# A change to a kernel

A Trainium2 kernel in Tile. Each change is traced through the code before it is run; then its result is given, and at the end why.

## The inputs

From the reference program:

~~~python
D_MODEL = 1024
BATCH = 1
SEQ = 512
DEPTH = 2
D_MIX = D_MODEL
D_FF = int(math.ceil(8 * D_MODEL / 3 / 256)) * 256
EPS = 1e-6
S5_W = D_MIX // 4
S5_GROUP = 16
S5_G = S5_W // S5_GROUP
S5_P = 64
HG_W = D_MIX // 4
HG_HEADS = 4
HG_DK = HG_W // HG_HEADS
HG_DV = HG_W // HG_HEADS
HG_CHUNK = 64
NSA_W = D_MIX - S5_W - HG_W
NSA_DH = 64
NSA_H = NSA_W // NSA_DH
NSA_G = 2
NSA_R = NSA_H // NSA_G
CMP_LEN = 32
CMP_STRIDE = 16
CMP_RATIO = CMP_LEN // CMP_STRIDE
SLC_LEN = 64
SLC_RATIO = SLC_LEN // CMP_STRIDE
N_SEL = 16
WIN = 512
Q_BLOCK = 128
FORCE_BONUS = 1e4
NEG_INF = -1e30
TINY = 1e-30
REL_BUCKETS = 32
REL_MAX_DIST = 1024
KV_W = NSA_G * NSA_DH
D_IN = S5_W + 4 * HG_W + NSA_W + 6 * KV_W + 3 * NSA_H
kernel_name = 'hymba_s5_hgrn2_nsa_macaron'
~~~

The reference program's inputs, by name, type and shape:

~~~text
x: float32 [1, 512, 1024]
ffn1_norm: float32 [2, 1024]
ffn1_w_gate: float32 [2, 1024, 2816]
ffn1_w_up: float32 [2, 1024, 2816]
ffn1_w_down: float32 [2, 2816, 1024]
mix_norm: float32 [2, 1024]
w_in: float32 [2, 1024, 2584]
w_out: float32 [2, 1024, 1024]
s5_lambda_re: float32 [2, 16, 64]
s5_lambda_im: float32 [2, 16, 64]
s5_log_dt: float32 [2, 16]
s5_b_re: float32 [2, 16, 64, 16]
s5_b_im: float32 [2, 16, 64, 16]
s5_c_re: float32 [2, 16, 16, 64]
s5_c_im: float32 [2, 16, 16, 64]
s5_d: float32 [2, 16, 16]
s5_w_glu: float32 [2, 256, 256]
hgrn_lb_logits: float32 [2, 256]
hgrn_norm: float32 [2, 64]
nsa_cmp_pos_k: float32 [2, 32, 64]
nsa_cmp_w1_k: float32 [2, 2048, 64]
nsa_cmp_w2_k: float32 [2, 64, 64]
nsa_cmp_pos_v: float32 [2, 32, 64]
nsa_cmp_w1_v: float32 [2, 2048, 64]
nsa_cmp_w2_v: float32 [2, 64, 64]
rel_bias: float32 [32, 8]
ffn2_norm: float32 [2, 1024]
ffn2_w_gate: float32 [2, 1024, 2816]
ffn2_w_up: float32 [2, 1024, 2816]
ffn2_w_down: float32 [2, 2816, 1024]
final_norm: float32 [1024]
~~~

## The kernel

This version passes the check below. Parts that the changes do not touch are left out, as marked.

~~~python
import math
from contextlib import ExitStack
import numpy as np
import concourse.bass as bass
import concourse.tile as tile
from concourse import mybir
from concourse.masks import make_identity
F32 = mybir.dt.float32
F32R = mybir.dt.float32r
I32 = mybir.dt.int32
U8 = mybir.dt.uint8
AF = mybir.ActivationFunctionType
OP = mybir.AluOpType
PSUM = bass.MemoryType.PSUM
DRAM = bass.MemoryType.DRAM
L, DM, FF, DEPTH = 512, 1024, 2816, 2
KT, FT = DM // 128, FF // 128
FH = FT // 2
# ... lines 19 to 22 left out
def drain(gen):
    while True:
        try:
            next(gen)
        except StopIteration as e:
            return e.value
class Weave:
    def __init__(self):
        self.live, self.now = [], 0.0
    def add(self, gen, weight=1.0):
        self.live.append([self.now, len(self.live), weight, gen])
    def run(self, until=None):
        while self.live:
# ... lines 36 to 39 left out
            except StopIteration:
                self.live.remove(e)
                if e[3] is until:
                    return
class Trunk:
    def __init__(self, ctx, tc, A):
        self.ctx, self.tc, self.nc, self.A = ctx, tc, tc.nc, A
        E = ctx.enter_context
        self.res = E(tc.tile_pool(name="res", bufs=1))
        self.wp = E(tc.tile_pool(name="wp", bufs=3))
        self.sm = E(tc.tile_pool(name="sm", bufs=8))
        self.pp = E(tc.tile_pool(name="pp", bufs=1, space=PSUM))
        self.dr = E(tc.tile_pool(name="dr", bufs=1, space=DRAM))
    LAG = (3, 4)
    DW = 3.0
    def pmt(self, shape=(128, 512), name="pm", tag="pv"):
        return self.pp.tile(list(shape), F32, tag=tag, name=name, bufs={"pd": 2, "pS": 2, "pT": 1, "po": 1, "pv": 2}[tag])
    def t2(self, shape=(128, 512), dt=F32, name="t2"):
        return self.mp.tile(list(shape), dt, tag="t2", name=name)
    def s(self, shape, name="s", dt=F32, bufs=None):
        return self.sm.tile(list(shape), dt, tag="s%d" % int(np.prod(shape[1:])), name=name, bufs=bufs)
    def rsqrt(self, v, n):
# ... lines 62 to 66 left out
        for _ in range(3):
# ... lines 68 to 70 left out
            y2 = self.s([128, n], "rsy")
            nc.vector.scalar_tensor_tensor(y2[:], t[:], 1.5, y, op0=OP.add, op1=OP.mult)
            y = y2[:]
        return y2
    def consts(self):
        nc, A, res = self.nc, self.A, self.res
# ... lines 77 to 90 stand in the diff
        self.hgn = res.tile([128, DEPTH], F32, name="hgn")
        nc.gpsimd.dma_start(self.hgn[:], A["hgn"])
        self.s5d = res.tile([128, DEPTH, 2], F32, name="s5d")
        nc.gpsimd.dma_start(self.s5d[:], A["s5d"])
        self.cmpb = res.tile([64, DEPTH, 2], F32, name="cmpb")
        self.cw2 = res.tile([64, DEPTH, 2, 64], F32, name="cw2")
        nc.gpsimd.dma_start(self.cw2[:], A["cw2"])
        self.r8 = res.tile([128, DEPTH, 16], F32, name="r8")
        self.ext = self.dr.tile([8, 640], F32, name="ext")
        self.tbl = self.dr.tile([8, 128, L], F32, name="tbl")
        self.sp = [self.dr.tile([5, 2, 128, 1024], F32, name="sp%d" % l) for l in range(DEPTH)]
# ... lines 102 to 117 stand in the diff
        for i in range(4):
            nc.tensor.matmul(ps[:, i:i + 1], self.acc[:, i * 128:(i + 1) * 128], self.ones[:, 0:1],
                             start=True, stop=True)
# ... lines 121 to 136 stand in the diff
        nc.vector.tensor_tensor(lo[:, :n], w[:, :n], h[:, :n].bitcast(F32), op=OP.subtract)
        return h, lo
    def mm3(self, ps, wh, wl, xh, xl, first, last):
        nc = self.nc
# ... lines 141 to 157 stand in the diff
        with self.tc.tile_pool(name="fp%d" % fi, bufs=1) as fp:
# ... lines 159 to 169 stand in the diff
                    nc.vector.tensor_tensor(hb[:, 1, f], t2[:], hb[:, 0, f].bitcast(F32), op=OP.subtract)
                    side = self.advance(side, 5.0)
                if a == 1:
                    self.norm_start()
                for m in range(KT):
                    ps = self.pmt(name="pd", tag="pd")
                    f0 = 0
                    for c in DCH:
                        h, lo = self.wload(A["dn"][fi, a, m][:, f0 * 128:(f0 + c) * 128], c * 128)
                        for j in range(c):
                            sl = slice(j * 128, (j + 1) * 128)
                            f = f0 + j
                            self.mm3(ps[:], h[:, sl], lo[:, sl], hb[:, 0, f], hb[:, 1, f], f == 0, f == FH - 1)
                        f0 += c
                    t = fp.tile([128, L], F32, tag="ft", name="ft", bufs=3)
                    nc.vector.tensor_tensor(t[:], ps[:], r05[:], op=OP.mult)
                    nc.vector.tensor_tensor(self.x[:, m], self.x[:, m], t[:], op=OP.add)
                    if a == 1:
                        self.norm_x(m, gi_next)
            self.advance(side, 1e9)
        self.norm_end()
    def advance(self, side, budget):
        while side is not None and budget > 0:
            try:
                budget -= next(side)
            except StopIteration:
                side = None
        return side
    def params(self):
        with self.tc.tile_pool(name="pp", bufs=1) as pool:
            yield from self.params_small(pool)
            for j in range(DEPTH):
                yield from self.params_layer(j, pool)
                yield from self.cmp_bias(j, pool)
                if j == 0:
                    yield from self.bias_line(pool)
    def bias_line(self, pool):
        nc, A = self.nc, self.A
        oh = pool.tile([32, L], F32, name="oh", tag="oh")
        rel = pool.tile([32, 8], F32, name="rel", tag="rel")
        nc.gpsimd.dma_start(oh[:], A["onehot"])
        nc.gpsimd.dma_start(rel[:], A["rel"])
        ps = self.pmt(name="pbl")
        nc.tensor.matmul(ps[:8], rel[:], oh[:], start=True, stop=True)
        e = pool.tile([8, 640], F32, name="extsb", tag="extsb")
# ... lines 215 to 221 stand in the diff
        nc.gpsimd.dma_start(flip[:], A["flip"])
        d = self.ext[:]
        for h in range(8):
            t = pool.tile([128, L], F32, name="tb", tag="pl_xt")
            nc.gpsimd.dma_start(t[:], bass.AP(tensor=d.tensor, offset=d.offset + h * 640, ap=[[1, 128], [1, L]]))
            ps = self.pmt(name="ptb")
            nc.tensor.matmul(ps[:], flip[:], t[:], start=True, stop=True)
            t = pool.tile([128, L], F32, name="tb2", tag="pl_AB")
            nc.scalar.copy(t[:], ps[:])
# ... lines 231 to 234 left out
        def T(nm, dt=F32):
# ... lines 236 to 252 left out
    def params_small(self, pool):
        nc, A = self.nc, self.A
        v = nc.vector
        n = DEPTH * 16
        def T(nm, w=n):
# ... lines 258 to 268 left out
        v.tensor_tensor(arg[:, n:n + 2], lbl[:, 0], mx[:], op=OP.subtract)
        v.tensor_tensor(arg[:, n + 2:n + 4], lbl[:, 1], mx[:], op=OP.subtract)
        e = self.exp_small(pool, arg[:], n + 4, "xs")
# ... lines 272 to 278 left out
        v.tensor_tensor(self.hgp[:, 0, 0], g0[:], g0[:], op=OP.subtract)
        v.tensor_tensor(self.hgp[:, 1, 0], g1[:], g0[:], op=OP.subtract)
# ... lines 281 to 292 left out
        for _ in range(7):
# ... lines 294 to 330 left out
        gr, gi = T("gr"), T("gi")
# ... lines 332 to 340 left out
        def cmul(o, a, b):
# ... lines 342 to 344 left out
            def V(tl):
# ... lines 346 to 353 left out
        P = [pool.tile([128, n, 9], F32, name="P%d" % j, tag="P%d" % j) for j in range(2)]
# ... lines 355 to 376 left out
        for _ in range(3):
# ... lines 378 to 380 left out
    def params_layer(self, l, pool):
        nc, A = self.nc, self.A
        v = nc.vector
        q = self.s5small
        G = slice(l * 16, (l + 1) * 16)
# ... lines 386 to 423 left out
        gr, gi = q["gr"][:, G], q["gi"][:, G]
# ... lines 425 to 446 left out
                v.tensor_copy(RV[j][:, :, s], q["P"][j][:, G, 7 - s])
        yield 1.5
        R = T("R", [128, 16, 16])
# ... lines 450 to 457 left out
        for b in range(4):
# ... lines 459 to 462 left out
            pr = self.pmt(name="pr")
# ... lines 464 to 489 left out
        nc, A = self.nc, self.A
# ... lines 491 to 513 left out
    def s5_half(self, l, hf, u, U):
# ... lines 515 to 536 left out
        M = self.t2(name="M5")
# ... lines 538 to 553 left out
        for g in range(8):
            o = slice((g % 4) * 128, (g % 4 + 1) * 128)
# ... lines 556 to 558 left out
        nc.scalar.copy(ysb[:].rearrange("p g c -> p (g c)"), pY[:])
        yield 3.6
        d = self.dr.tile([128, L], F32, tag="s5y", name="s5y", bufs=2)
# ... lines 562 to 565 left out
        return self.gelu2(y[:], 128, L)
    def gelu2(self, y, p, n):
# ... lines 568 to 574 left out
        nc.scalar.activation(t_, t_, AF.Tanh, scale=GC)
# ... lines 576 to 578 left out
    def s5_glu(self, l, y2):
# ... lines 580 to 583 left out
        for m in range(2):
            ps = self.pmt(name="pglu")
# ... lines 586 to 588 left out
            nc.scalar.activation(t[:], ps[:], AF.Tanh, scale=0.25)
# ... lines 590 to 592 left out
            y = self.y[m] = [self.t2(dt=F32R, name="y") for _ in range(2)]
            hi, lo = [a[:].rearrange("p (c s) -> p c s", s=8) for a in y]
            nc.scalar.activation(hi, tn, AF.Copy, scale=0.25)
            v.scalar_tensor_tensor(lo, tn, 0.25, hi.bitcast(F32), op0=OP.mult, op1=OP.subtract)
    def silu_ps(self, ps, name):
        nc = self.nc
        h = self.t2(name=name + "h")
        nc.vector.scalar_tensor_tensor(h[:], ps[:], 0.5, self.rbc[:], op0=OP.mult, op1=OP.mult)
        t = self.t2(name=name)
        nc.scalar.activation(t[:], h[:], AF.Tanh)
        nc.vector.scalar_tensor_tensor(t[:], t[:], 1.0, h[:], op0=OP.add, op1=OP.mult)
        return t
    def hg_f(self, l, pr, ps):
# ... lines 606 to 608 left out
        v.tensor_tensor(z[:], ps[:], self.rbc[:], op=OP.mult)
        v.tensor_scalar(z[:], z[:], -80.0, None, op0=OP.max)
        e = self.t2(name="he")
        nc.scalar.activation(e[:], z[:], AF.Exp, scale=-1.0)
        v.tensor_scalar(z[:], e[:], 1.0, None, op0=OP.add)
        sg = self.t2(name="hs")
        v.reciprocal(sg[:], z[:])
        lb, om = self.hgp[:, l, 0, pr:pr + 1], self.hgp[:, l, 1, pr:pr + 1]
        v.scalar_tensor_tensor(e[:], e[:], om, sg[:], op0=OP.mult, op1=OP.mult)
        v.tensor_scalar(sg[:], sg[:], om, lb, op0=OP.mult, op1=OP.add)
        v.tensor_scalar(sg[:], sg[:], TINY, 1.0, op0=OP.max, op1=OP.min)
        return sg, e
# ... lines 621 to 658 stand in the diff
                nb = L // (2 * m)
                tv = tot[:, :2 * nb].rearrange("p (b two) -> p b two", two=2)
                Qn, Kn = self.t2(name="hQ"), self.t2(name="hK")
                Qv, Kv, Qo, Ko = [a[:].rearrange("p (b two m) -> p b two m", two=2, m=m) for a in (Q, K, Qn, Kn)]
                qb, kb = (slice(0, nb), slice(0, nb)) if lev < 7 else (slice(1, 2), slice(0, 1))
                w = qb.stop - qb.start
                v.tensor_tensor(Qo[:, qb, 1], Qv[:, qb, 1], tv[:, qb, 0:1].to_broadcast([128, w, m]), op=OP.mult)
                v.tensor_tensor(Ko[:, kb, 0], Kv[:, kb, 0], tv[:, kb, 1:2].to_broadcast([128, w, m]), op=OP.mult)
                nc.scalar.copy(Qo[:, qb, 0], Qv[:, qb, 0])
                nc.scalar.copy(Ko[:, kb, 1], Kv[:, kb, 1])
                if lev < 7:
                    t2_ = self.t2(name="htot")
                    v.tensor_tensor(t2_[:, :nb], tv[:, :, 0], tv[:, :, 1], op=OP.mult)
# ... lines 672 to 698 stand in the diff
        nc.scalar.activation(sq[:], po[:], AF.Square)
        yield 4.4
        pn = self.pmt(name="phn", tag=tag)
        for i in range(4):
            nc.tensor.matmul(pn[:, 2 * i:2 * i + 2], sq[:, i * 128:(i + 1) * 128], self.hsel[:], start=True, stop=True)
        ms = self.s([128, 8], "hms")
# ... lines 705 to 708 left out
        v.tensor_copy(rx[:], rs[:, :, None].to_broadcast([128, 8, 64]))
        pb = self.pmt(name="phb", tag=tag)
        for i in range(4):
            nc.tensor.matmul(pb[:, i * 128:(i + 1) * 128],
                             rx[:, 2 * i:2 * i + 2].rearrange("p a b -> p (a b)"), self.idn[:], start=True, stop=True)
        v.scalar_tensor_tensor(g[:], g[:], self.hgn[:, l:l + 1], pb[:], op0=OP.mult, op1=OP.mult)
        v.tensor_tensor(g[:], ho[:], g[:], op=OP.mult)
        self.y[2 + pr] = self.split(g[:])
    def split(self, a):
        hi, lo = (self.t2(dt=F32R, name="y") for _ in range(2))
        self.nc.scalar.copy(hi[:], a)
        self.nc.vector.tensor_tensor(lo[:], a, hi[:].bitcast(F32), op=OP.subtract)
        return hi, lo
    def cmp_in(self, ps):
        nc = self.nc
        kk = self.mp.tile([128, 2, L], F32, tag="kk", name="kk", bufs=1)
        for g in range(2):
            r = slice(64 * g, 64 * g + 64)
            nc.vector.tensor_tensor(kk[0:64, g], ps[r], self.rbc[r], op=OP.mult)
        nc.scalar.copy(kk[64:128, :, 0:L - 1], kk[0:64, :, 1:L])
        return kk
    def cmp_hidden(self, l, kv, kk):
        nc = self.nc
        w1 = [self.t2([128, 4, 128], name="cw1") for _ in range(2)]
        for j in range(2):
            nc.sync.dma_start(w1[j][:], self.A["cw1"][l, kv][:, 4 * j:4 * j + 4])
        ps = self.pmt([128, 2, 32], name="pch")
        for j in range(8):
            nc.tensor.matmul(ps[:], w1[j // 4][:, j % 4], kk[:, :, 2 * j:2 * j + 497:16], start=j == 0, stop=j == 7)
        hi = self.s([64, 2, 32], "chi", bufs=2)
        nc.scalar.copy(hi[:], ps[64:128])
        y = self.s([64, 2, 32], "cy", bufs=2)
# ... lines 741 to 745 left out
    def cmp_k(self, l, h2):
        nc = self.nc
        ps = self.pmt(name="pck")
        nc.tensor.matmul(ps[:64, :64], self.cw2[:, l, 0], h2[:64, 0:64], start=True, stop=True)
        kc = self.mp.tile([128, 64], F32, tag="kc", name="kc", bufs=1)
# ... lines 751 to 753 left out
    def cmp_v(self, l, h2):
        nc = self.nc
        out = []
        for g in range(2):
            r4 = self.s([64, 4, 32], "r4", bufs=2)
            nc.vector.tensor_copy(r4[:], h2[:64, None, 32 * g:32 * g + 32].to_broadcast([64, 4, 32]))
            ps = self.pmt(name="pcv")
            nc.tensor.matmul(ps[:, :64], r4[:].rearrange("p a b -> p (a b)"), self.cw2[:, l, 1], start=True, stop=True)
            vc = self.mp.tile([128, 2, 128], F32, tag="vc", name="vc", bufs=2)
# ... lines 763 to 783 left out
    def nsa_q(self, ps):
# ... lines 785 to 788 left out
        for e in range(2):
            r = slice(64 * e, 64 * e + 64)
            o = slice(64 - 64 * e, 128 - 64 * e)
            q = self.t2(dt=F32R, name="q")
            nc.scalar.copy(q[r], z[r])
            nc.vector.tensor_tensor(q[o], z[r], q[r].bitcast(F32), op=OP.subtract)
            out.append(q)
        return out
    def nsa_gates(self, ps):
        nc = self.nc
        z = self.t2(name="zg")
        nc.vector.tensor_tensor(z[:24], ps[:24], self.rbc[:24], op=OP.mult)
        nc.vector.tensor_scalar(z[:24], z[:24], -80.0, None, op0=OP.max)
        p = self.pmt(name="pgt")
        for i in range(4):
            nc.tensor.transpose(p[:, i * 24:(i + 1) * 24], z[:24, i * 128:(i + 1) * 128], self.idn[:24, :24])
        g = self.mp.tile([128, 4, 24], F32, tag="gates", name="gates", bufs=1)
        gf = g[:].rearrange("p a b -> p (a b)")
        nc.scalar.activation(gf, p[:, :96], AF.Exp, scale=-1.0)
# ... lines 808 to 814 left out
    def nsa_cmp(self, g, T, Q, kc, gates):
# ... lines 816 to 818 left out
        def weights(i):
            n = 8 * i + 7
            ps = self.pmt(name="psc", tag="pS")
            Pt = self.mp.tile([128, 4, 32], F32, tag="pc", name="pc", bufs=2)
            P = Pt[:]
            v.memset(P, 0.0)
            mx, sm_ = self.s([128, 4], "cmx"), self.s([128, 4], "csm")
            for r in range(4):
                nc.tensor.matmul(ps[:, r * 32:r * 32 + n], Q[r][:, i * 128:(i + 1) * 128].bitcast(F32),
                                 kc[:, g * 32:g * 32 + n], start=True, stop=True)
            for r in range(4):
                tb = T[r][:, 415 - 128 * i:415 - 128 * i + 16 * (n - 1) + 1:16]
                v.tensor_tensor_reduce(P[:, r, :n], ps[:, r * 32:r * 32 + n], tb, 1.0, -1e29, OP.add, OP.max,
                                       mx[:, r:r + 1])
            v.tensor_scalar(mx[:], mx[:], -1.0, None, op0=OP.mult)
            for r in range(4):
                nc.scalar.activation(P[:, r, :n], P[:, r, :n], AF.Exp, bias=mx[:, r:r + 1], accum_out=sm_[:, r:r + 1])
# ... lines 836 to 839 left out
            v.tensor_tensor(P, P, w[:, :, None].to_broadcast([128, 4, 32]), op=OP.mult)
            return P
        def turn(i, P):
            pt = self.pmt(name="pct", tag="pT")
            nc.tensor.transpose(pt[:, :128], P.rearrange("p r c -> p (r c)"), self.idn[:])
            nc.scalar.copy(PT[:, i * 128:(i + 1) * 128], pt[:, :128])
# ... lines 846 to 850 left out
                turn(i - 1, prev)
                yield 0.1
            prev = cur
        return PT
    def nsa(self, st):
        nc = self.nc
# ... lines 857 to 863 stand in the diff
            T[g] = [self.bias_tile(4 * g + r) for r in range(4)]
            pcT[g] = yield from self.nsa_cmp(g, T[g], st["kq", g][1], st["kc"], gates)
        def scores(g, hp, e, i):
            h = 4 * g + 2 * hp + e
            KS, Q = st["kq", g]
            q, tb = Q[2 * hp + e], T[g][2 * hp + e]
            n = 128 * (i + 1)
            nm = max(n, 256)
            qs = slice(i * 128, (i + 1) * 128)
            mx, sm_ = self.s([128, 2], "mx"), self.s([128, 2], "smx")
            P = []
            for b in range(2):
                kh, kl = KS[b]
                ps = self.pmt(name="psS", tag="pS")
                nc.tensor.matmul(ps[:, :nm], q[:, qs], kh[:, :nm], start=True, stop=False)
                nc.tensor.matmul(ps[:, :nm], q[:, qs], kl[:, :nm], start=False, stop=True)
                p = self.t2(name="P")
                v.tensor_tensor_reduce(p[:, :n], ps[:, :n], tb[:, L - n:], 1.0, -1e29, OP.add, OP.max,
                                       mx[:, b:b + 1])
                P.append(p)
            v.tensor_scalar(mx[:], mx[:], -1.0, None, op0=OP.mult)
            for b in range(2):
                nc.scalar.activation(P[b][:, :n], P[b][:, :n], AF.Exp, bias=mx[:, b:b + 1],
# ... lines 887 to 890 left out
            for b in range(2):
                v.tensor_scalar(P[b][:, :n], P[b][:, :n], sm_[:, b:b + 1], None, op0=OP.mult)
            return P
        def turn(g, hp, e, i, P):
            R = []
            n = 128 * (i + 1)
            for b in range(2):
                pt = self.pmt(name="ppt", tag=("pT", "pv")[b])
                for j in range(i + 1):
                    nc.tensor.transpose(pt[:, j * 128:(j + 1) * 128], P[b][:, j * 128:(j + 1) * 128], self.idn[:])
                PT = self.t2(name="PT")
# ... lines 902 to 918 stand in the diff
        lt, lm = self.LAG
        yield from start(0)
        nxt = start(1)
        for k in range(n + lm):
            if 8 <= k < 16:
                for _ in range(1 if k < 15 else 99):
                    yield next(nxt, 0.01)
            if k < n:
                P[k] = scores(*units[k])
                yield 0.3 + 0.2 * units[k][3]
# ... lines 929 to 937 stand in the diff
        nc = self.nc
        W = [self.wload(self.A["wtok"][l, c0, j], 1024) for j in range(2)]
        V = [self.t2([128, 2, 256], name=name) for _ in range(2)]
        class VV:
            def __getitem__(s_, k):
                return V[k[1] // 2][k[0], k[1] % 2, k[2]]
        for i in range(4):
            ps = self.pmt(name="pd", tag="pd")
            for k in range(KT):
                h, lo = W[k // 4]
                sl = slice((k % 4) * 256, (k % 4 + 1) * 256)
                ts = slice(i * 128, (i + 1) * 128)
                xh, xl = self.xs[:, 0, k, ts], self.xs[:, 1, k, ts]
                nc.tensor.matmul(ps[:, :256], xh, h[:, sl], start=k == 0, stop=False)
                nc.tensor.matmul(ps[:, :256], xl, h[:, sl], start=False, stop=False)
                nc.tensor.matmul(ps[:, :256], xh, lo[:, sl], start=False, stop=k == KT - 1)
                if k % 4 == 3:
                    yield 1.3
            nc.vector.tensor_scalar(V[i // 2][:, i % 2], ps[:, :256], self.rcol[:, i:i + 1], None, op0=OP.mult)
        return VV()
    def mixer(self, l, gi_next):
        nc, A = self.nc, self.A
        with self.tc.tile_pool(name="mp%d" % l, bufs=46) as mp:
            self.mp = mp
            self.y = [None] * KT
            W = Weave()
# ... lines 964 to 970 stand in the diff
            def nsa_qk(g):
                KS = self.nsa_k((yield from win(10 + 3 * g)))
                Qa = self.nsa_q((yield from win(11 + 3 * g)))
                Qb = self.nsa_q((yield from win(12 + 3 * g)))
                return KS, Qa + Qb
            done, us, st = [], [], {}
            def s5():
                y2 = []
                for hf in range(2):
                    y2.append((yield from self.s5_half(l, hf, *us[hf])))
                yield from self.s5_glu(l, y2)
                mixed()
            def hg(pr, h):
                yield from self.hg_pair(l, pr, *h, st["VI"])
                mixed()
            def mixed():
                done.append(1)
                if len(done) == 3:
                    W.add(self.wout(l, 0, range(4)), 0.5)
            def fill():
                while "g0" not in st or len(done) < 3:
                    yield 1.0
                yield from self.wout(l, 1, (4, 5))
            def dense():
                for hf in range(2):
                    us.append(self.s5_in(l, hf, (yield from win(hf))))
                W.add(s5(), 1.0)
                h = yield from hg_inputs(1)
                W.add(hg(1, h), 1.0)
                kk = self.cmp_in((yield from win(8)))
                st["kc"] = self.cmp_k(l, (yield from self.cmp_hidden(l, 0, kk)))
                kk = self.cmp_in((yield from win(9)))
                st["vc"] = self.cmp_v(l, (yield from self.cmp_hidden(l, 1, kk)))
                st["gates"] = self.nsa_gates((yield from self.dense_x(A["wgt"][l], 24)))
                st["VN"] = yield from self.dense_tok(l, 1, "vn")
                st["kq", 0] = yield from nsa_qk(0)
                W.add(self.nsa(st), 1.0)
                W.add(fill(), 0.5)
                st["kq", 1] = yield from nsa_qk(1)
            h = drain(hg_inputs(0))
            st["VI"] = drain(self.dense_tok(l, 0, "vi"))
            W.add(hg(0, h), 1.0)
            W.add(dense(), self.DW)
            W.run()
            self.norm_start()
            drain(self.wout(l, 2, (6, 7), gi_next))
        self.norm_end()
    def wout(self, l, part, cs, gi_next=None):
        nc = self.nc
        n = len(cs)
        for m in range(KT):
            h, lo = self.wload(self.A["wo"][l, m][:, cs[0] * 128:(cs[0] + n) * 128], n * 128)
            ps = self.pmt(name="pd", tag="pd")
            for j, c in enumerate(cs):
                sl = slice(j * 128, (j + 1) * 128)
                self.mm3(ps[:], h[:, sl], lo[:, sl], self.y[c][0][:], self.y[c][1][:], j == 0, j == n - 1)
            nc.vector.tensor_tensor(self.x[:, m], self.x[:, m], ps[:], op=OP.add)
            if part == 2:
                self.norm_x(m, gi_next)
# ... lines 1030 to 1050 stand in the diff
def _bucket(dist):
    n = np.maximum(dist, 0)
    nf = np.maximum(n, 16).astype(np.float32)
    large = 16 + (np.log(nf / np.float32(16)) / np.float32(math.log(64.0)) * np.float32(16)).astype(np.int32)
    return np.where(n < 16, n, np.minimum(large, 31))
def _layout(inp):
    a = {k: np.asarray(v) for k, v in inp.items()}
    r = {}
    c = np.ascontiguousarray
    def tiles(w, m):
        K, M = w.shape
        return w.reshape(K // 128, 128, M // m, m).transpose(2, 1, 0, 3)
    def cols(v):
        return v.reshape(-1, 128).T
    r["x"] = c(a["x"][0].T.reshape(KT, 128, L).transpose(1, 0, 2))
    r["gains"] = c(np.stack([cols(v) for v in (a["ffn1_norm"][0], a["ffn1_norm"][1], a["mix_norm"][0], a["mix_norm"][1],
                                               a["ffn2_norm"][0], a["ffn2_norm"][1], a["final_norm"])], 1))
    gu, dn = [], []
    for l in range(DEPTH):
        for f in ("ffn1", "ffn2"):
            gu.append(np.stack([tiles(a[f + "_w_gate"][l], 128), tiles(a[f + "_w_up"][l], 128)], 1))
            w = a[f + "_w_down"][l]
            dn.append(np.stack([tiles(w[h * FH * 128:(h + 1) * FH * 128], 128) for h in range(2)]))
    r["gu"] = c(np.stack(gu).reshape(4, FT, 2, 128, 1024))
    r["dn"] = c(np.stack(dn).reshape(4, 2, KT, 128, FH * 128))
    U, HQ, HF, HI, HG, NQ, KV, GT = 0, 256, 512, 768, 1024, 1280, 1792, 2560
    ar = np.arange
    def kvc(j, g):
        return KV + j * 128 + g * 64 + ar(64)
    order = [U + ar(128), U + 128 + ar(128)]
    for p in range(2):
        order += [HQ + p * 128 + ar(128), HF + p * 128 + ar(128), HG + p * 128 + ar(128)]
    order += [KV + ar(128), KV + 128 + ar(128)]
    for g in range(2):
        order += [np.concatenate([kvc(2, g), kvc(4, g)]), NQ + g * 256 + ar(128), NQ + g * 256 + 128 + ar(128)]
    order = np.concatenate(order)
    tok = np.concatenate([HI + ar(256)] + [np.concatenate([kvc(3, g), kvc(5, g)]) for g in range(2)])
    r["win"] = c(np.stack([tiles(a["w_in"][l][:, order], 128) for l in range(DEPTH)]).reshape(DEPTH, 16, 128, 1024))
    r["wgt"] = c(np.stack([tiles(a["w_in"][l][:, GT:], 24) for l in range(DEPTH)]).reshape(DEPTH, 128, 192))
    wt = np.stack([tiles(a["w_in"][l][:, tok], 256) for l in range(DEPTH)])
    r["wtok"] = c(wt.reshape(DEPTH, 2, 128, 2, 1024).transpose(0, 1, 3, 2, 4))
    r["wo"] = c(np.stack([tiles(a["w_out"][l], 128) for l in range(DEPTH)]).reshape(DEPTH, KT, 128, 1024))
    def cat(u, w):
        return np.concatenate([u, w], 0)
    lam = np.stack([a["s5_lambda_re"], a["s5_lambda_im"]]).transpose(3, 0, 1, 2).reshape(64, 2, DEPTH * 16)
    r["lam"] = c(cat(lam, lam))
    r["ldt"] = c(np.broadcast_to(a["s5_log_dt"].reshape(1, DEPTH * 16), (128, DEPTH * 16)))
    br, bi = (a[n].transpose(0, 2, 1, 3) for n in ("s5_b_re", "s5_b_im"))
    r["s5b"] = c(np.stack([np.concatenate([br, bi], 1), np.concatenate([bi, br], 1)], 1))
    cr, ci = (a[n].transpose(0, 3, 1, 2) for n in ("s5_c_re", "s5_c_im"))
    r["s5c"] = c(np.stack([np.concatenate([cr, ci], 1), np.concatenate([ci, cr], 1)], 1))
# ... lines 1102 to 1104 left out
    r["hgn"] = c(np.concatenate([a["hgrn_norm"].T] * 2, 0))
    w1 = np.stack([a["nsa_cmp_w1_k"], a["nsa_cmp_w1_v"]], 1).reshape(DEPTH, 2, 2, 8, 2, 64, 64)
    r["cw1"] = c(w1.transpose(0, 1, 4, 5, 3, 2, 6).reshape(DEPTH, 2, 128, 8, 128))
    pos = np.stack([a["nsa_cmp_pos_k"], a["nsa_cmp_pos_v"]], 1).reshape(DEPTH, 2, 2, 8, 2, 64)
    r["cpos"] = c(pos.transpose(0, 1, 4, 5, 3, 2).reshape(DEPTH, 2, 128, 8, 2))
    r["cw2"] = c(np.stack([a["nsa_cmp_w2_k"], a["nsa_cmp_w2_v"]], 1).transpose(2, 0, 1, 3))
    r["rel"] = c(a["rel_bias"])
    oh = np.zeros((32, L), np.float32)
    oh[_bucket(511 - ar(L)), ar(L)] = 1.0
    r["onehot"] = oh
    r["flip"] = c(np.eye(128, dtype=np.float32)[::-1])
    sgn = np.ones((128, 1), np.float32)
    sgn[:64] = -1.0
    r["sgn"] = sgn
    hsel = np.zeros((128, 2), np.float32)
# ... lines 1120 to 1130 stand in the diff
        for h in range(16):
            for s1 in range(s + 1):
                sh[h * 8 + s1 + 7 - s, s, h * 8 + s1] = 1.0
    r["shift"] = sh
    return r
def kernel(**inputs):
    import concourse.bacc as bacc
    from concourse.bass_utils import run_bass_kernel_spmd as run
    nc = bacc.Bacc("TRN2", target_bir_lowering=False, num_devices=1)
    arrays, A = {}, {}
    for name, a in _layout(inputs).items():
        arrays["in_" + name] = a
        A[name] = nc.dram_tensor("in_" + name, a.shape, mybir.dt.from_np(a.dtype), kind="ExternalInput").ap()
    out = nc.dram_tensor("out_0", (128, KT, L), F32, kind="ExternalOutput").ap()
# ... lines 1145 to 1148 left out
    return np.ascontiguousarray(o.transpose(1, 0, 2).reshape(DM, L).T)[None]
~~~

## The check

Each version is built for the chip and then run in the instruction-level simulator with its race detector on. The run must end, and the outputs must be finite and agree with the reference within bounds. A version can fail by a data race, a semaphore race, a deadlock, NaN or inf, wrong values, a read of memory that it has not written, or a refusal by the build. The simulator fills memory that was never written with NaN and refuses most reads of bytes that still belong to an earlier tile. Tile gives a tile its slot at its first write; tiles of one tag take their slots in the order in which the code first writes them, while other ready work may be reordered; a deadlock over slots is found when the kernel is built. The race detector takes semaphore waits and drains, with what follows from them, as order. Queue order serves between TensorE's matmuls and transposes, except in the row-tile case below; on another engine it does not order a compute instruction's write after an earlier compute instruction's read, whatever the distance. It also counts as data races, when nothing orders them, two engines on one PSUM bank and 32-partition quadrant, reads included; two matmuls from different row tiles of one tiling mode into one bank and quadrant; and two Pool instructions in which different Q7 cores both read or both write the same 16 partitions, the cores being counted from each operand's start partition. A wait on an engine's compute instruction covers its earlier compute instructions. Most reads of SBUF or PSUM bytes last written under another tensor's name are refused, padding included.

## Change 1, to the kernel above

~~~diff
--- before.py
+++ after.py
@@ -77,14 +77,14 @@
         self.gains = res.tile([128, 7, KT], F32, name="gains")
         nc.scalar.dma_start(self.gains[:], A["gains"])
         self.x = res.tile([128, KT, L], F32, name="x")
-        for k in range(KT):
-            nc.scalar.dma_start(self.x[:, k], A["x"][:, k])
         self.xs = res.tile([128, 2, KT, L], F32R, name="xs")
         self.idn = res.tile([128, 128], F32, name="idn")
         make_identity(nc, self.idn[:])
         self.ones = res.tile([128, 2], F32, name="ones")
         nc.vector.memset(self.ones[:], 1.0)
-        self.mask = res.tile([128, 7, 128], U8, name="mask")
+        self.mask = res.tile([128, 6, 64], U8, name="mask")
+        self.id64 = res.tile([128, 64], F32, name="id64")
+        nc.vector.tensor_tensor(self.id64[:], self.idn[:, 0:64], self.idn[:, 64:128], op=OP.add)
         self.hsel = res.tile([128, 2], F32, name="hsel")
         nc.gpsimd.dma_start(self.hsel[:], A["hsel"])
         self.hgp = res.tile([128, DEPTH, 2, 2], F32, name="hgp")
@@ -102,16 +102,21 @@
     def norm_start(self):
         self.acc = self.wp.tile([128, L], F32, tag="acc", name="acc", bufs=2)
     def norm_x(self, k, gi):
+        self.norm_sq(k)
+        if gi is not None:
+            self.norm_split(k, gi)
+    def norm_split(self, k, gi):
+        nc = self.nc
+        g = self.gains[:, gi, k:k + 1]
+        nc.scalar.activation(self.xs[:, 0, k], self.x[:, k], AF.Identity, scale=g)
+        nc.vector.scalar_tensor_tensor(self.xs[:, 1, k], self.x[:, k], g, self.xs[:, 0, k].bitcast(F32),
+                                       op0=OP.mult, op1=OP.subtract)
+    def norm_sq(self, k):
         nc = self.nc
         sq = self.acc if k == 0 else self.wp.tile([128, L], F32, tag="sq", name="sq", bufs=2)
         nc.scalar.activation(sq[:], self.x[:, k], AF.Square)
         if k:
             nc.vector.tensor_tensor(self.acc[:], self.acc[:], sq[:], op=OP.add)
-        if gi is not None:
-            g = self.gains[:, gi, k:k + 1]
-            nc.scalar.activation(self.xs[:, 0, k], self.x[:, k], AF.Identity, scale=g)
-            nc.vector.scalar_tensor_tensor(self.xs[:, 1, k], self.x[:, k], g, self.xs[:, 0, k].bitcast(F32),
-                                           op0=OP.mult, op1=OP.subtract)
     def norm_end(self):
         nc = self.nc
         ps = self.pmt(name="pss")
@@ -121,16 +126,22 @@
         v = self.s([128, 4], "ms")
         nc.vector.tensor_scalar(v[:], ps[:, 0:4], 1.0 / DM, EPS, op0=OP.mult, op1=OP.add)
         self.rcol = self.rsqrt(v[:], 4)
+    def norm_rows(self):
+        nc = self.nc
         pb = self.pmt(name="pbc")
         for i in range(4):
             nc.tensor.matmul(pb[:, i * 128:(i + 1) * 128], self.rcol[:, i:i + 1].to_broadcast([128, 128]),
                              self.idn[:], start=True, stop=True)
         self.rbc = self.wp.tile([128, L], F32, tag="rbc", name="rbc", bufs=2)
         nc.scalar.copy(self.rbc[:], pb[:])
-    def wload(self, src, n, eng=None):
-        nc = self.nc
+    def wload(self, src, n):
+        return self.wsplit(self.wraw(src, n), n)
+    def wraw(self, src, n):
         w = self.wp.tile([128, 1024], F32, tag="wraw", name="wraw", bufs=4)
-        (eng or nc.sync).dma_start(w[:, :n], src)
+        self.nc.sync.dma_start(w[:, :n], src)
+        return w
+    def wsplit(self, w, n):
+        nc = self.nc
         h = self.wp.tile([128, 1024], F32R, tag="whi", name="whi")
         nc.scalar.copy(h[:, :n], w[:, :n])
         lo = self.wp.tile([128, 1024], F32R, tag="wlo", name="wlo")
@@ -141,17 +152,46 @@
         nc.tensor.matmul(ps, wh, xh, start=first, stop=False)
         nc.tensor.matmul(ps, wh, xl, start=False, stop=False)
         nc.tensor.matmul(ps, wl, xh, start=False, stop=last)
-    def dense_x(self, src, m=128):
+    def dense_x(self, src, m=128, tag="pd"):
         h, lo = self.wload(src, KT * m)
-        ps = self.pmt(name="pd", tag="pd")
+        ps = self.pmt(name="pd", tag=tag)
         for k in range(KT):
             sl = slice(k * m, (k + 1) * m)
             self.mm3(ps[:m], h[:, sl], lo[:, sl], self.xs[:, 0, k], self.xs[:, 1, k], k == 0, k == KT - 1)
             if k % 2:
                 yield 1.3
         return ps
-    def ffn(self, fi, gi_next, side=None):
+    def begin(self, fi, gi):
+        nc = self.nc
+        raw, mats, pre, done = [], [], [], []
+        for k in range(KT):
+            nc.sync.dma_start(self.x[:, k], self.A["x"][:, k])
+            if k in (0, 3, 6):
+                raw.append(self.wraw(self.A["gu"][fi, len(raw) // 2, len(raw) % 2], KT * 128))
+        self.norm_start()
+        for k in range(KT):
+            self.norm_split(k, gi)
+            if k in (0, 3, 6):
+                mats.append(self.wsplit(raw[len(mats)], KT * 128))
+                pre.append(self.pmt(name="pd", tag=("pd", "pd", "pS")[len(pre)]))
+                done.append(0)
+            for j, (h, lo) in enumerate(mats):
+                for q in range(done[j], k + 1):
+                    sl = slice(q * 128, (q + 1) * 128)
+                    self.mm3(pre[j][:], h[:, sl], lo[:, sl], self.xs[:, 0, q], self.xs[:, 1, q], q == 0, q == KT - 1)
+                done[j] = k + 1
+        for k in range(KT):
+            self.norm_sq(k)
+        self.norm_end()
+        pre.append(drain(self.dense_x(self.A["gu"][fi, 1, 1], tag="pS")))
+        return pre
+    def ffn(self, fi, gi_next, side=None, pre=()):
+        pre = list(pre)
+        def dense(f, j):
+            return pre.pop(0) if pre else drain(self.dense_x(A["gu"][fi, f, j]))
         nc, A = self.nc, self.A
+        pre = pre or [dense(0, 0)]
+        self.norm_rows()
         r05 = self.wp.tile([128, L], F32, tag="r05", name="r05", bufs=1)
         nc.vector.tensor_scalar(r05[:], self.rbc[:], 0.5, None, op0=OP.mult)
         rbc = self.rbc
@@ -159,11 +199,11 @@
             for a in range(2):
                 hb = fp.tile([128, 2, FH, L], F32R, tag="hb", name="hb")
                 for f in range(FH):
-                    pg = drain(self.dense_x(A["gu"][fi, a * FH + f, 0]))
+                    pg = dense(a * FH + f, 0)
                     t = fp.tile([128, L], F32, tag="ft", name="ft", bufs=3)
                     nc.vector.tensor_tensor(t[:], pg[:], rbc[:], op=OP.mult)
                     nc.scalar.activation(t[:], t[:], AF.Silu)
-                    pu = drain(self.dense_x(A["gu"][fi, a * FH + f, 1]))
+                    pu = dense(a * FH + f, 1)
                     t2 = fp.tile([128, L], F32, tag="ft2", name="ft2", bufs=2)
                     nc.vector.tensor_tensor(t2[:], t[:], pu[:], op=OP.mult)
                     nc.scalar.copy(hb[:, 0, f], t2[:])
@@ -215,7 +255,7 @@
         nc.vector.memset(e[:, L:], NEG)
         nc.vector.tensor_copy(e[:, :L], ps[:8])
         nc.gpsimd.dma_start(self.ext[:], e[:])
-        mk = pool.tile([128, 7, 128], F32, name="mk", tag="pl_b4", bufs=2)
+        mk = pool.tile([128, 6, 64], F32, name="mk", tag="pl_AB")
         nc.gpsimd.dma_start(mk[:], A["mask"])
         nc.vector.tensor_copy(self.mask[:], mk[:])
         flip = pool.tile([128, 128], F32, name="flip", tag="flip")
@@ -621,38 +661,45 @@
     def hg_pair(self, l, pr, q, f, k, g, V, tag="pv"):
         nc = self.nc
         v = nc.vector
-        AT = [self.t2([128, 4, 128], name="AT") for _ in range(2)]
-        A1 = [self.t2([128, 2, 128], name="A1") for _ in range(2)]
+        AT = self.t2([128, 2, 4, 64], name="AT")
+        AF_ = AT[:].rearrange("p e b t -> p (e b) t")
+        A0 = self.t2([128, 2, 4, 64], name="A0")
+        A1 = self.t2([128, 2, 2, 128], name="A1")
         A2 = [self.t2([128, 2, 256], name="A2") for _ in range(2)]
-        def prod(K, Q, e):
-            p = self.pmt([128, 4, 128], name="plv", tag=tag)
-            r = slice(64 * e, 64 * e + 64)
-            for b in range(4):
-                o = slice(b * 128, (b + 1) * 128)
-                nc.tensor.matmul(p[:, b], K[r, o], Q[r, o], start=True, stop=True)
+        def prod(K, Q):
+            p = self.pmt([128, 2, 4, 64], name="plv", tag=tag)
+            for e in range(2):
+                r = slice(64 * e, 64 * e + 64)
+                for b in range(4):
+                    for h in range(2):
+                        o = slice(b * 128 + h * 64, b * 128 + h * 64 + 64)
+                        nc.tensor.matmul(p[64 * h:64 * h + 64, e, b], K[r, o], Q[r, o], start=True, stop=True)
             return p
-        for e in range(2):
-            p = prod(k, q, e)
-            v.tensor_tensor(AT[e][:], p[:], self.idn[:, None, :].to_broadcast([128, 4, 128]), op=OP.mult)
-        yield 1.75
+        p = prod(k, q)
+        v.tensor_tensor(AF_, p[:].rearrange("p e b t -> p (e b) t"),
+                        self.id64[:, None, :].to_broadcast([128, 8, 64]), op=OP.mult)
+        yield 0.9
         Q = self.t2(name="hQ")
         v.tensor_tensor(Q[:], q[:], f[:], op=OP.mult)
         K, tot = k, f
         m = 1
         for lev in range(9):
             P = []
-            for e in range(2):
-                r = slice(64 * e, 64 * e + 64)
-                if lev < 7:
-                    P.append(prod(K, Q, e))
-                    continue
-                p = self.pmt(name="plv", tag=tag)
-                P.append(p)
-                for b in range(2):
-                    if lev == 7:
-                        nc.tensor.matmul(p[:, b * 128:(b + 1) * 128], K[r, b * 256:b * 256 + 128],
-                                         Q[r, b * 256 + 128:b * 256 + 256], start=True, stop=True)
-                    else:
+            if lev < 6:
+                P = prod(K, Q)
+            elif lev < 8:
+                P = self.pmt([128, 2, 256], name="plv", tag=tag)
+                for e in range(2):
+                    r = slice(64 * e, 64 * e + 64)
+                    for b in range(L // (2 * m)):
+                        nc.tensor.matmul(P[:m, e, b * m:(b + 1) * m], K[r, 2 * b * m:(2 * b + 1) * m],
+                                         Q[r, (2 * b + 1) * m:(2 * b + 2) * m], start=True, stop=True)
+            else:
+                for e in range(2):
+                    r = slice(64 * e, 64 * e + 64)
+                    p = self.pmt(name="plv", tag=tag)
+                    P.append(p)
+                    for b in range(2):
                         nc.tensor.matmul(p[:, b * 256:(b + 1) * 256], K[r, b * 128:b * 128 + 128],
                                          Q[r, 256:512], start=True, stop=True)
             if lev < 8:
@@ -672,27 +719,34 @@
                     tot = t2_
                 K, Q = Kn, Qn
                 m *= 2
+            if lev < 6:
+                v.copy_predicated(AF_, self.mask[:, lev, None, :].to_broadcast([128, 8, 64]),
+                                  P[:].rearrange("p e b t -> p (e b) t"))
+            elif lev == 6:
+                nc.scalar.copy(A0[0:64].rearrange("p e b t -> p e (b t)"), P[0:64])
+            elif lev == 7:
+                nc.scalar.copy(A1[:].rearrange("p e b t -> p e (b t)"), P[:])
+            else:
+                for e in range(2):
+                    nc.scalar.copy(A2[e][:].rearrange("p a b -> p (a b)"), P[e][:])
+            yield 0.9
+        po = self.pmt(name="pho", tag=tag)
+        mm = []
+        for b in range(8):
+            h = slice(64 * (b % 2), 64 * (b % 2) + 64)
+            mm.append(lambda e, c, b=b, h=h: (V[h, b // 2, c], AT[h, e, b // 2], b, 1))
+        for b in range(4):
+            mm.append(lambda e, c, b=b: (V[0:64, b, c], A0[0:64, e, b], 2 * b + 1, 1))
+        for b in range(2):
+            mm.append(lambda e, c, b=b: (V[:, 2 * b, c], A1[:, e, b], 4 * b + 2, 2))
+        for b in range(2):
+            mm.append(lambda e, c, b=b: (V[:, b, c], A2[e][:, b], 4, 4))
+        for i, f_ in enumerate(mm):
             for e in range(2):
-                if lev < 7:
-                    v.copy_predicated(AT[e][:], self.mask[:, lev, None, :].to_broadcast([128, 4, 128]), P[e][:])
-                elif lev == 7:
-                    nc.scalar.copy(A1[e][:].rearrange("p a b -> p (a b)"), P[e][:, :256])
-                else:
-                    nc.scalar.copy(A2[e][:].rearrange("p a b -> p (a b)"), P[e][:])
-            yield 1.75
-        po = self.pmt(name="pho", tag=tag)
-        for e in range(2):
-            c = slice((2 * pr + e) * 64, (2 * pr + e) * 64 + 64)
-            o = po[64 * e:64 * e + 64]
-            for b in range(4):
-                ob = o[:, b * 128:(b + 1) * 128]
-                nc.tensor.matmul(ob, V[:, b, c], AT[e][:, b], start=b == 0, stop=b == 0, skip_group_check=True)
-                if b % 2:
-                    nc.tensor.matmul(ob, V[:, b - 1, c], A1[e][:, b // 2], start=False, stop=b == 1,
-                                     skip_group_check=True)
-            for b in range(2):
-                nc.tensor.matmul(o[:, 256:512], V[:, b, c], A2[e][:, b], start=False, stop=b == 1,
-                                 skip_group_check=True)
+                c = slice((2 * pr + e) * 64, (2 * pr + e) * 64 + 64)
+                w, x, b, n = f_(e, c)
+                nc.tensor.matmul(po[64 * e:64 * e + 64, b * 64:(b + n) * 64], w, x, start=i == 0,
+                                 stop=i == len(mm) - 1, skip_group_check=True)
         ho = self.t2(name="ho")
         nc.scalar.copy(ho[:], po[:])
         sq = self.t2(name="hsq")
@@ -857,7 +911,7 @@
         v = nc.vector
         V, gates = st["VN"], st["gates"]
         T, pcT, po = {}, {}, {}
-        units = [(g, hp, e, i) for g in range(2) for hp in range(2) for e in range(2) for i in range(4)]
+        units = [(g, hp, e, i) for g in range(2) for hp in range(2) for i in range(4) for e in range(2)]
         def start(g):
             while ("kq", g) not in st:
                 yield 1.0
@@ -902,17 +956,18 @@
                 nc.scalar.copy(PT[:, :n], pt[:, :n])
                 R.append(PT)
             return R
-        def mix(g, hp, e, i, R):
-            if (e, i) == (0, 0):
+        def mix(g, hp, i, R):
+            if i == 0:
                 po[0] = self.pmt(name="pno", tag="po")
                 nc.tensor.matmul(po[0][:], st["vc"][g][:, hp], pcT[g][:], start=True, stop=False, skip_group_check=True)
             qs = slice(i * 128, (i + 1) * 128)
             for b in range(2):
                 for j in range(i + 1):
                     c = slice(g * 128 + 64 * b, g * 128 + 64 * b + 64)
-                    nc.tensor.matmul(po[0][64 * e:64 * e + 64, qs], V[:, j, c], R[b][:, j * 128:(j + 1) * 128],
-                                     start=False, stop=b == 1 and j == i, skip_group_check=True)
-            if (e, i) == (1, 3):
+                    for e in range(2):
+                        nc.tensor.matmul(po[0][64 * e:64 * e + 64, qs], V[:, j, c], R[e][b][:, j * 128:(j + 1) * 128],
+                                         start=False, stop=b == 1 and j == i, skip_group_check=True)
+            if i == 3:
                 self.y[4 + 2 * g + hp] = self.split(po[0][:])
         P, R = {}, {}
         n = len(units)
@@ -929,9 +984,10 @@
             if 0 <= k - lt < n:
                 R[k - lt] = turn(*units[k - lt], P.pop(k - lt))
                 yield 0.15 * (units[k - lt][3] + 1)
-            if 0 <= k - lm < n:
-                mix(*units[k - lm], R.pop(k - lm))
-                yield 0.44 * (units[k - lm][3] + 1)
+            if 0 <= k - lm < n and units[k - lm][2]:
+                g, hp, e, i = units[k - lm]
+                mix(g, hp, i, (R.pop(k - lm - 1), R.pop(k - lm)))
+                yield 0.44 * (i + 1)
                 if k - lm == 15:
                     st["g0"] = True
     def dense_tok(self, l, c0, name):
@@ -964,7 +1020,10 @@
             def win(j):
                 return (yield from self.dense_x(A["win"][l, j]))
             def hg_inputs(pr):
-                q = self.silu_ps((yield from win(2 + 3 * pr)), "hq")
+                ps = yield from win(2 + 3 * pr)
+                if pr == 0:
+                    self.norm_rows()
+                q = self.silu_ps(ps, "hq")
                 f, k = self.hg_f(l, pr, (yield from win(3 + 3 * pr)))
                 g = self.silu_ps((yield from win(4 + 3 * pr)), "hg")
                 return q, f, k, g
@@ -1030,21 +1089,21 @@
             yield 0.65 * n
     def final(self, out):
         nc = self.nc
+        self.norm_rows()
         for k in range(KT):
-            o = self.wp.tile([128, L], F32, tag="sq", name="o", bufs=2)
-            nc.vector.scalar_tensor_tensor(o[:], self.x[:, k], self.gains[:, 6, k:k + 1], self.rbc[:],
-                                           op0=OP.mult, op1=OP.mult)
-            nc.sync.dma_start(out[:, k], o[:])
+            o = self.x[:, k]
+            nc.vector.scalar_tensor_tensor(o, o, self.gains[:, 6, k:k + 1], self.rbc[:], op0=OP.mult, op1=OP.mult)
+            nc.sync.dma_start(out[:, k], o)
 def trunk(tc, A, out):
     with ExitStack() as ctx:
         T = Trunk(ctx, tc, A)
         T.consts()
-        T.norm_start()
-        for k in range(KT):
-            T.norm_x(k, 0)
-        T.norm_end()
+        pre = T.begin(0, 0)
         for l in range(DEPTH):
-            T.ffn(2 * l, 2 + l, T.params() if l == 0 else None)
+            if l == 0:
+                T.ffn(0, 2, T.params(), pre)
+            else:
+                T.ffn(2 * l, 2 + l)
             T.mixer(l, 4 + l)
             T.ffn(2 * l + 1, l + 1 if l + 1 < DEPTH else None)
         T.final(out)
@@ -1120,11 +1179,11 @@
     hsel[:64, 0] = 1.0
     hsel[64:, 1] = 1.0
     r["hsel"] = hsel
-    i = ar(128)
-    mk = np.zeros((128, 7, 128), np.float32)
-    for j in range(7):
-        m = 1 << j
-        mk[:, j] = ((i[:, None] // (2 * m) == i[None] // (2 * m)) & (i[:, None] % (2 * m) < m) & (i[None] % (2 * m) >= m))
+    i, j = ar(128)[:, None] % 64, ar(64)[None]
+    mk = np.zeros((128, 6, 64), np.float32)
+    for n in range(6):
+        m = 1 << n
+        mk[:, n] = (i // (2 * m) == j // (2 * m)) & (i % (2 * m) < m) & (j % (2 * m) >= m)
     r["mask"] = mk
     sh = np.zeros((128, 8, 128), np.float32)
     for s in range(8):
~~~

### Trace

1. The hunks, in order.
- `consts`: the `x` loads leave; `mask` becomes [128, 6, 64]; new `id64`.
- `norm_x` splits into `norm_sq` and `norm_split`.
- `norm_rows` (tile `pb`, tag `rbc`) leaves `norm_end`; `wload` splits into `wraw` and `wsplit`.
- `dense_x` takes a tag; new `begin` holds PSUM tiles of tags pd, pd, pS, pS; `ffn` consumes `pre` and calls `norm_rows`.
- `ffn` loop: `dense(...)` replaces the direct calls.
- `mk` becomes [128, 6, 64] under tag `pl_AB`.
- `hg_pair`: `prod` writes one PSUM tile [128, 2, 4, 64] for both heads; levels 6 and 7 each write one tile [128, 2, 256] for both heads; new `A0`; the `po` accumulation is rebuilt.
- `nsa`: `units` reordered, `mix` handles both `e`.
- `hg_inputs`: `norm_rows` after the first projection.
- `final`: `norm_rows`, scaling in place in `x`.
- `trunk` calls `begin`; the host mask becomes [128, 6, 64].

2. `id64`. Both inputs are views of `idn` that start at partition 0, written by `make_identity` before. For p < 64, `idn[p, 0:64]` holds the one; for p ≥ 64, `idn[p, 64:128]` holds it at column p − 64. So `id64[p, p % 64] = 1`, a legal VectorE add in SBUF.

3. `begin`, slots. Tag `wraw` has 4 slots and gets 3 loads at k = 0, 3, 6, with indices `gu[0,0,0]`, `gu[0,0,1]`, `gu[0,1,0]`. `whi` and `wlo` take the pool's `bufs=3`; three of each are live through k = 7. The fourth, from `dense_x(gu[0,1,1], tag="pS")`, needs a release; the first `whi` is released after its q = 7 matmuls, which depend only on `xs[:, :, 7]`. No cycle forms there.

4. `begin`, accumulation. `pre[0]` runs q = 0 at k = 0, then one q a trip. `pre[1]` opens at k = 3 with `range(0, 4)`, `pre[2]` at k = 6 with `range(0, 7)`; at k = 7 each runs q = 7 with `last` true. Each is its own PSUM tile, so each interleaved group has its own bank and its own `start`. `norm_split(k)` writes `xs[:, :, k]` before any q ≤ k is read. `x[:, k]` is loaded in the first loop.

5. `ffn`, PSUM slots. Does holding pd, pd, pS, pS block `norm_end` or `norm_rows`? Both call `self.pmt(name=...)` with the default tag pv, which has 2 slots of its own, so `rbc` can be formed. `pre.pop(0)` returns gate f0, up f0, gate f1, up f1, the order in which `begin` built them. At f = 2 `dense` asks for a pd slot, which `pg` of f0 frees once `t` is written. For later calls `pre = pre or [dense(0, 0)]` runs after `nc, A` are bound, and `pre` is the empty list when `dense` tests it, so it drains `gu[fi, 0, 0]`, which f = 0 pops. `r05` follows `norm_rows`.

6. Moved `norm_rows` in the mixer. `hg_inputs(0)` is drained first, and `norm_rows` stands before `silu_ps(ps, "hq")`, the first reader of `self.rbc`. `dense_tok` reads `rcol`, which `norm_end` still sets. In `final` the in-place scale and the store of `x[:, k]` are ordered by Tile's tracking of the tile `x`.

7. `mk` under `pl_AB`: it is read once by `tensor_copy(self.mask[:], mk[:])` and so released before `tb2` takes the tag. The `bufs` of the tag's other users lie in lines left out.

8. `prod`, geometry. The tile is 2·4·64 = 512 fp32 columns, 2048 bytes a partition, exactly one bank. The line is `nc.tensor.matmul(p[64 * h:64 * h + 64, e, b], K[r, o], Q[r, o], start=True, stop=True)` with `r = slice(64 * e, 64 * e + 64)`.
- e = 0, b = 0, h = 0: operands on partitions 0–63, output partitions 0–63, columns 0–63.
- e = 0, b = 3, h = 0 and h = 1: operands on 0–63, outputs 0–63 and 64–127, columns 192–255.
- e = 1, b = 0, h = 0: operands on 64–127, output partitions 0–63, columns 256–319.
- e = 1, b = 3, h = 1: operands on 64–127, output 64–127, columns 448–511.
All are 64×64 matmuls, one tiling mode.

9. Do two row tiles meet in one bank and quadrant? The Trainium skill, TensorE: Matmul & The Clock Gate, says the row tile follows the start partition of the operands and the column tile that of the output. So e = 0 is row tile 0 and e = 1 is row tile 64. Both write quadrants 0–1 (h = 0) and quadrants 2–3 (h = 1) of the single bank of `p`. The Trainium skill, PSUM — Partial Sum Buffer, states that different row tiles may not access one bank at the same time, that software must synchronise them, and that disjoint columns do not help.

10. What orders them? The sixteen matmuls follow one another on TensorE with no reader of `p` between them; the first reader, `v.tensor_tensor(AF_, p[:]...)`, comes after all sixteen. Tile gives two TensorE instructions queue order only, and the check does not accept queue order across row tiles. The removed code allocated `p` inside `prod(K, Q, e)`, one tile per `e`, so each row tile had its own bank; that separation goes with the removed block. The e = 1 matmuls wait on nothing that the e = 0 matmuls signal. This pair is an unordered access on every schedule, first at `p = prod(k, q)` in layer 0, `pr` = 0.

11. The same pattern recurs. Levels 0–5 call `prod`. Level 6, m = 64, writes `P[:64, e, b*64:(b+1)*64]` for b = 0..3; level 7, m = 128, writes `P[:128, e, ...]` for b = 0, 1; both put the two `e` in one bank. In `po`, `h` alternates with b: b = 0 uses operands on 0–63 and b = 1 on 64–127, both into `po[64*e:64*e+64]`, again two row tiles in one bank and quadrant.

12. Values of `hg_pair`, briefly. At level 6, `A0[0:64, e, b]` holds keys b·128..b·128+63 against queries b·128+64..b·128+127, and it lands in `po` column block 2b + 1 with `V[0:64, b, c]`, which matches. `start=i == 0` fires once for each `e`, on separate quadrants; the eight diagonal blocks overwrite cleared columns and the later entries add. The indices agree.

13. `mix`. With `LAG = (3, 4)`, at k = 5 the unit k − 4 = 1 has e = 1; `R[0]` was made at k = 3 and `R[1]` at k = 4, so both pops succeed. Unit 15 has e = 1, so `st["g0"]` is still set. Operands span all 128 partitions and the two `e` write different quadrants. Two more `t2` tiles stay live per step, while `hg_pair` holds one fewer; the total against 46 slots cannot be formed from the printed lines.

14. Weighing. `begin`, `ffn`, `norm_rows` and `mix` close on printed lines. A slot shortage in `t2` is possible but not shown. The row-tile conflict in `prod` is certain on every schedule and is reached before those of level 6, level 7 and `po`. The forecast is a data race on the PSUM bank of `plv`, at the first `prod(k, q)`.

Verdict before the run: it fails with a data race (chance of passing: 4 in 100).

### Result

The version failed with a data race.

~~~text
PsumBankConflict: PSUM bank conflict (core 0): PE WRITE(plv_3758) and the earlier PE WRITE(plv_3758) both use PSUM bank 5, partitions 0-31, and nothing orders them: the earlier instruction is PE instruction #1884 and engine PE is only synchronized with PE instructions through #1829. PSUM collision: two Tensor Engine matmuls from different row tiles (stationary operands at SBUF partitions 0 and 64, tiling mode 64x64) write the same PSUM bank quadrant (partitions 0-63 and 0-63) without ordering. The PE array runs different row tiles of one tiling mode concurrently; on trn2 this is NRT error 1004 (PSUM_COLLISION) at 4 or more fp32 columns per matmul and silently wrong sums at 1-2 columns.
Prior Instruction I-3765 :  PE Matmult out=[dt.float32@plv_3758_set+192:[[512, 64], [1, 64]]] in=[dt.float32@hq_3554_set+384:[[512, 64], [1, 64]], dt.float32@he_3591_set+384:[[512, 64], [1, 64]]] start_tensor_calc=True stop_tensor_calc=True tile_size=(64, 64) tile_position=(0, 0) 
Current Instruction I-3767 :  PE Matmult out=[dt.float32@plv_3758_set+256:[[512, 64], [1, 64]]] in=[dt.float32@hq_3554_set+32768:[[512, 64], [1, 64]], dt.float32@he_3591_set+32768:[[512, 64], [1, 64]]] start_tensor_calc=True stop_tensor_calc=True tile_size=(64, 64) tile_position=(64, 0) 
~~~

## Trying a fix

Steps 8 to 10 found it: I-3765 (`plv_3758` offset 192, e = 0, b = 3) and I-3767 (offset 256, e = 1, b = 0) are row tiles 0 and 64 on bank 5. Each `e` needs its own tile; step 11's levels 6, 7 and `po` are mended too.

~~~diff
--- before.py
+++ after.py
@@ -663,20 +663,18 @@
         v = nc.vector
         AT = self.t2([128, 2, 4, 64], name="AT")
-        AF_ = AT[:].rearrange("p e b t -> p (e b) t")
         A0 = self.t2([128, 2, 4, 64], name="A0")
         A1 = self.t2([128, 2, 2, 128], name="A1")
         A2 = [self.t2([128, 2, 256], name="A2") for _ in range(2)]
-        def prod(K, Q):
-            p = self.pmt([128, 2, 4, 64], name="plv", tag=tag)
-            for e in range(2):
-                r = slice(64 * e, 64 * e + 64)
-                for b in range(4):
-                    for h in range(2):
-                        o = slice(b * 128 + h * 64, b * 128 + h * 64 + 64)
-                        nc.tensor.matmul(p[64 * h:64 * h + 64, e, b], K[r, o], Q[r, o], start=True, stop=True)
+        def prod(K, Q, e):
+            p = self.pmt([128, 4, 64], name="plv", tag=tag)
+            r = slice(64 * e, 64 * e + 64)
+            for b in range(4):
+                for h in range(2):
+                    o = slice(b * 128 + h * 64, b * 128 + h * 64 + 64)
+                    nc.tensor.matmul(p[64 * h:64 * h + 64, b], K[r, o], Q[r, o], start=True, stop=True)
             return p
-        p = prod(k, q)
-        v.tensor_tensor(AF_, p[:].rearrange("p e b t -> p (e b) t"),
-                        self.id64[:, None, :].to_broadcast([128, 8, 64]), op=OP.mult)
+        for e in range(2):
+            p = prod(k, q, e)
+            v.tensor_tensor(AT[:, e], p[:], self.id64[:, None, :].to_broadcast([128, 4, 64]), op=OP.mult)
         yield 0.9
         Q = self.t2(name="hQ")
@@ -687,11 +685,12 @@
             P = []
             if lev < 6:
-                P = prod(K, Q)
+                P = [prod(K, Q, e) for e in range(2)]
             elif lev < 8:
-                P = self.pmt([128, 2, 256], name="plv", tag=tag)
                 for e in range(2):
                     r = slice(64 * e, 64 * e + 64)
+                    p = self.pmt([128, 256], name="plv", tag=tag)
+                    P.append(p)
                     for b in range(L // (2 * m)):
-                        nc.tensor.matmul(P[:m, e, b * m:(b + 1) * m], K[r, 2 * b * m:(2 * b + 1) * m],
+                        nc.tensor.matmul(p[:m, b * m:(b + 1) * m], K[r, 2 * b * m:(2 * b + 1) * m],
                                          Q[r, (2 * b + 1) * m:(2 * b + 2) * m], start=True, stop=True)
             else:
@@ -721,10 +720,13 @@
                 m *= 2
             if lev < 6:
-                v.copy_predicated(AF_, self.mask[:, lev, None, :].to_broadcast([128, 8, 64]),
-                                  P[:].rearrange("p e b t -> p (e b) t"))
+                for e in range(2):
+                    v.copy_predicated(AT[:, e], self.mask[:, lev, None, :].to_broadcast([128, 4, 64]), P[e][:])
             elif lev == 6:
-                nc.scalar.copy(A0[0:64].rearrange("p e b t -> p e (b t)"), P[0:64])
+                for e in range(2):
+                    nc.scalar.copy(A0[0:64, e].rearrange("p b t -> p (b t)"), P[e][0:64])
+                nc.scalar.copy(A0[64:128], AT[64:128])
             elif lev == 7:
-                nc.scalar.copy(A1[:].rearrange("p e b t -> p e (b t)"), P[:])
+                for e in range(2):
+                    nc.scalar.copy(A1[:, e].rearrange("p b t -> p (b t)"), P[e][:])
             else:
                 for e in range(2):
@@ -733,9 +735,8 @@
         po = self.pmt(name="pho", tag=tag)
         mm = []
-        for b in range(8):
-            h = slice(64 * (b % 2), 64 * (b % 2) + 64)
-            mm.append(lambda e, c, b=b, h=h: (V[h, b // 2, c], AT[h, e, b // 2], b, 1))
         for b in range(4):
-            mm.append(lambda e, c, b=b: (V[0:64, b, c], A0[0:64, e, b], 2 * b + 1, 1))
+            mm.append(lambda e, c, b=b: (V[0:64, b, c], AT[0:64, e, b], 2 * b, 1))
+        for b in range(4):
+            mm.append(lambda e, c, b=b: (V[:, b, c], A0[:, e, b], 2 * b + 1, 1))
         for b in range(2):
             mm.append(lambda e, c, b=b: (V[:, 2 * b, c], A1[:, e, b], 4 * b + 2, 2))
~~~

Each `plv` bank now sees one row tile between its allocation and its readers. `A0` rows 64–127 carry the odd diagonal blocks, so `po` gets only operands starting at partition 0. Every `po` column still has a first write after the `start`. Two pv slots suffice, as in the kernel before the change, and no t2 tile is added. The risk is a fault later in the run, or an objection to 64-row then 128-row modes in `po`. Chance of passing: 84 in 100.

The patched version passed the check.

The run confirms that the patched version builds, ends and agrees with the reference; it was not run on a chip. The patch cures the fault: the heads' `plv` outputs lie in separate tiles, and `po` reads only operands starting at partition 0. "Each `e` needs its own tile" is too strong: a wait would order them too. It gives up one PSUM tile and one readout for both heads, and adds a copy into `A0[64:128]`. The level 6, level 7 and `po` hunks were not tested alone.

## Why change 1 failed

The rule comes from the message and agrees with the Trainium skill, PSUM — Partial Sum Buffer: two row tiles of one tiling mode that write one bank and quadrant collide unless something orders them. Disjoint columns do not help. With 64 columns per matmul, above the threshold of 4, a chip would be exposed to error 1004 too. Before the change, `prod(K, Q, e)` allocated `p` once per `e`, and `po` took only operands that span all 128 partitions.

The trace in hindsight. Steps 8 to 10 decided it. Step 3's "depend only on `xs[:, :, 7]`" is false: those matmuls also read `h` and `lo` and add into `pre[0]`; its conclusion stands. Step 10's "layer 0, `pr` = 0" is likely, but the message does not name them. Step 11's further conflicts at levels 6 and 7 and in `po` were not reached in the failing run; the patched version has none of them. Steps 7 and 13 rested on left-out lines; the failing version built and the patched version passed, which settles the slot doubts over `pl_AB` and `t2`.

To carry over. When a change merges several matmul outputs into one PSUM tile, list the operands' start partition and the output quadrants of each matmul. Two row tiles of one tiling mode writing one bank and quadrant can be cured by separate PSUM tiles, a wait or an explicit drain between them, or operands arranged so that both fall in one row tile. The patched `po` does the last: its 64-row operands all start at partition 0, and the others fill all 128 partitions.
